# A change to a kernel

A Trainium2 kernel in Tile. Each change is traced through the code before it is run; then its result is given, and at the end why.

## The inputs

From the reference program:

~~~python
D_MODEL = 1024
BATCH = 1
SEQ = 2048
DEPTH = 1
N_MEM = 256
D_MIX = D_MODEL
RET_WIDTH = D_MIX // 2
RET_HEADS = 4
RET_HEAD_DIM = RET_WIDTH // RET_HEADS
POOL_WIDTH = D_MIX - RET_WIDTH
POOL_WINDOWS = (2, 4, 8, 16)
POOL_GROUP = POOL_WIDTH // len(POOL_WINDOWS)
IN_COLS = 4 * RET_WIDTH + POOL_WIDTH
CHUNK = 128
ROPE_BASE = 10000.0
XA_HEADS = 4
XA_HEAD_DIM = D_MODEL // XA_HEADS
D_FF = ((8 * D_MODEL // 3 + 255) // 256) * 256
CONV_WIDTH = 3
EPS = 1e-6
kernel_name = "hybrid_retention_pool_trunk"
_drawn_inputs = setup_inputs
def setup_inputs(seed: int = 0) -> dict:
    key = jax.random.key(seed)
    ks = jax.random.split(key, 24)
    def nrm(k, shape, scale):
        return jax.random.normal(k, shape, jnp.float32) * scale
    L = DEPTH
    x = nrm(ks[0], (BATCH, SEQ, D_MODEL), 1.0)
    mem = nrm(ks[1], (BATCH, N_MEM, D_MODEL), 1.0)
    offs = jax.random.randint(ks[2], (BATCH, 1), 0, 1024, dtype=jnp.int32)
    positions = (offs + jnp.arange(SEQ, dtype=jnp.int32)[None, :]).astype(jnp.int32)
    return {
        "x": x,
        "mem": mem,
        "positions": positions,
        "mix_norm_g": 1.0 + nrm(ks[3], (L, D_MODEL), 0.02),
        "w_in": nrm(ks[4], (L, D_MODEL, IN_COLS), D_MODEL ** -0.5),
        "ret_gn_g": 1.0 + nrm(ks[5], (L, RET_WIDTH), 0.02),
        "pool_w": nrm(ks[6], (L, len(POOL_WINDOWS), POOL_GROUP, POOL_GROUP), POOL_GROUP ** -0.5),
        "pool_scale": 0.5 + nrm(ks[7], (L, POOL_WIDTH), 0.1),
        "w_out": nrm(ks[8], (L, D_MIX, D_MODEL), (2.0 * D_MIX) ** -0.5),
        "xa_norm_g": 1.0 + nrm(ks[9], (L, D_MODEL), 0.02),
        "mem_norm_g": 1.0 + nrm(ks[10], (D_MODEL,), 0.02),
        "xa_wq": nrm(ks[11], (L, D_MODEL, D_MODEL), D_MODEL ** -0.5),
        "xa_wkv": nrm(ks[12], (L, D_MODEL, 2 * D_MODEL), D_MODEL ** -0.5),
        "xa_wo": nrm(ks[13], (L, D_MODEL, D_MODEL), (2.0 * D_MODEL) ** -0.5),
        "ffn_norm_g": 1.0 + nrm(ks[14], (L, D_MODEL), 0.02),
        "ffn_w_up": nrm(ks[15], (L, D_MODEL, 2 * D_FF), D_MODEL ** -0.5),
        "ffn_conv_w": nrm(ks[16], (L, CONV_WIDTH, 2 * D_FF), CONV_WIDTH ** -0.5),
        "ffn_conv_b": nrm(ks[17], (L, 2 * D_FF), 0.01),
        "ffn_w_down": nrm(ks[18], (L, D_FF, D_MODEL), (2.0 * D_FF) ** -0.5),
        "final_norm_g": 1.0 + nrm(ks[19], (D_MODEL,), 0.02),
    }
def setup_inputs(seed=0):
    import zlib
    import numpy as np
    out = dict(_drawn_inputs(seed))
    spreads = {}
    factors = {'mix_norm_g': 4.544,
     'ret_gn_g': 8.0,
     'xa_norm_g': 8.0,
     'mem_norm_g': 8.0,
     'ffn_norm_g': 15.086,
     'ffn_conv_b': 30.091,
     'final_norm_g': 8.057}
    for name, (base, spread) in spreads.items():
        noise = np.random.default_rng([zlib.crc32(name.encode()), seed]).standard_normal(out[name].shape)
        drawn = base * np.exp(spread * noise) if base else spread * noise
        out[name] = __import__('jax').numpy.asarray(drawn.astype(out[name].dtype))
    for name, factor in factors.items():
        out[name] = (out[name] * factor).astype(out[name].dtype)
    return out
~~~

## The kernel

This version passes the check below. Parts that the changes do not touch are left out, as marked.

~~~python
import math
from contextlib import ExitStack, nullcontext
import concourse.bass as bass
import concourse.tile as tile
from concourse import mybir
from concourse._compat import with_exitstack
F32 = mybir.dt.float32
F32R = mybir.dt.float32r
I32 = mybir.dt.int32
AF = mybir.ActivationFunctionType
ALU = mybir.AluOpType
AX = mybir.AxisListType
P = 128
D = 1024
KT = D // P
SEQ = 2048
NMEM = 256
T = 1024
SUB = 512
NB = SEQ // T
NS = T // SUB
HEADS = 4
DFF = 2816
NF = DFF // P
# ... lines 25 to 56 left out
    def take(self, n=1):
        best = self.oldest(n)
        assert best is not None, "no room"
        i = best[1]
        for j in range(n):
            del self.freed[i + j]
        return Region(self, i, n)
# ... lines 64 to 67 left out
        at = arena.base + first * w
# ... lines 69 to 81 left out
    def take(self, n=1):
        fits = [(a.oldest(n), at) for at, a in enumerate(self.arenas) if a.oldest(n) is not None]
        assert fits, "no room"
        return self.arenas[min(fits)[1]].take(n)
# ... lines 86 to 91 left out
    def take(self, most=99):
        i = next(i for i in self.freed if i < most)
        self.freed.remove(i)
        r = self.one[i].take()
        r.back = lambda: self.freed.append(i)
        return r
@with_exitstack
def trunk(ctx, tc, xT, memT, pos, w_qkgu, w_v, wkv, wqT, wo, wout_r, wout_p, poolT, w_up, w_dn, vecs, consts, outT):
    nc = tc.nc
    pe, act, dve, pool, sp = nc.tensor, nc.scalar, nc.vector, nc.gpsimd, nc.sync
    cp = ctx.enter_context(tc.tile_pool(name="cp", bufs=1))
# ... lines 103 to 110 left out
    X = G[:, : 2 * KT * T].rearrange("p (j t) -> p j t", t=T)
# ... lines 112 to 115 left out
    B = Joined(Arena(G, 16 * T, 12, T), new_e(F32R))
# ... lines 117 to 120 left out
    R = cp.tile([P, 3 * T], F32, tag="R", name="R")
    Q = cp.tile([P, 3 * T], F32R, tag="Q", name="Q")
    S = [new_s(F32, j) for j in range(2)]
    raws = Places([(R, j * T) for j in range(3)] + [(r, 0) for r in S], T)
    prs = Places([(Q, j * T) for j in range(3)], T)
    vc = cp.tile([P, vecs.shape[1]], F32, tag="vecs", name="vecs")
    cs_t = cp.tile([P, consts.shape[1]], F32, tag="consts", name="consts")
# ... lines 128 to 134 left out
    pscale, gng = vec(4), vec(4)
# ... lines 136 to 140 left out
    def cst(n):
        nonlocal o
        o += n
        return cs_t[:, o - n : o]
    ident, one = cst(P), cst(1)
    dmat = [cst(P) for _ in range(HEADS)]
    xi, xi2, zeta = cst(HEADS), cst(HEADS), cst(HEADS)
    invf, half_pi, icnt = cst(1), cst(1), cst(16)
    lg = [math.log1p(-(2.0 ** (-5 - h))) for h in range(HEADS)]
# ... lines 150 to 157 left out
    state = cp.tile([P, HEADS, P], F32, tag="state", name="state")
    halo = cp.tile([P, 2 * NF, 2], F32, tag="halo", name="halo")
# ... lines 160 to 181 left out
    def tt(eng, out, a, b, op):
        return eng.tensor_tensor(out=out, in0=a, in1=b, op=op)
# ... lines 184 to 189 left out
    def bcast(v, n):
        return v.rearrange("p (a o) -> p a o", o=1).to_broadcast([P, v.shape[1], n])
    def split(src, hi, lo, g=None, kept=False):
        if g is None:
            one = act.activation(hi, src, AF.Copy)
            two = tt(dve, lo, src, hi.bitcast(F32), ALU.subtract)
        else:
            one = act.activation(hi, src, AF.Identity, scale=g)
            two = stt(lo, src, g, hi.bitcast(F32), ALU.mult, ALU.subtract)
        if kept:
            tc.keep_in_program_order(one)
        if kept == "both":
            tc.keep_in_program_order(two)
    def passes(ps, lhs, rhs, start, stop, more=False):
        (lh, ll), (rh, rl) = lhs, rhs
        pe.matmul(ps, lh, rh, start=start, stop=False, skip_group_check=more)
        pe.matmul(ps, lh, rl, start=False, stop=False, skip_group_check=more)
        latest[0] = pe.matmul(ps, ll, rh, start=False, stop=stop, skip_group_check=more)
    def new_raw():
        r = raws.take()
        r.free()
        return r.f
    def new_pair():
        r = prs.take()
        r.free()
        return r.r.rearrange("p (i n) -> p i n", i=2)
    def pairs(raw):
        out = []
        for h in range(2):
            r = raw[h] if isinstance(raw, list) else raw[:, h * SUB : (h + 1) * SUB]
            pr = new_pair()
            split(r, pr[:, 0], pr[:, 1])
# ... lines 222 to 226 left out
        for _ in range(3):
# ... lines 228 to 234 left out
    turned, chained = [], []
    latest = [None]
    def finish():
        for _ in behind[0]:
            pass
    def unit(raw, rhs, evac, order=range(KT)):
        units([raw if isinstance(raw, list) else pairs(raw)], rhs, [evac], order, lambda k: k)
    def units(weights, rhs, evacs, order, at):
        ps = [[single() if NS * n + s == 5 else mmps() for s in range(NS)] for n, _ in enumerate(weights)]
# ... lines 244 to 257 left out
    def load_tile(src, room=None):
        raw = new_raw() if room is None else room.f
        fetched[0] = sp.dma_start(raw, src.rearrange("p k n -> p (k n)"))
        return raw
# ... lines 262 to 264 left out
        ps = aux()
# ... lines 266 to 273 left out
    def spread(y, outs, keep=True, late=False):
# ... lines 275 to 278 left out
        at = 0
        one_pair = prs.take() if late else None
        for out in outs:
# ... lines 282 to 284 left out
            for i, v in enumerate((yh.bitcast(F32), yl)):
                di = d.r[:, i * SUB : i * SUB + n * P]
                last = tt(dve, di.rearrange("p (a b) -> p a b", a=n), ident.rearrange("p (o b) -> p o b", o=1).to_broadcast([P, n, P]), bcast(v[:, at : at + n], P), ALU.mult)
# ... lines 288 to 292 left out
            act.activation(out, ps, AF.Copy)
            at += n
        return last
    def spread_steps(y, outs):
# ... lines 297 to 301 left out
        for s in range(len(outs)):
            ds.append(prs.take())
            for i, v in enumerate((yh.bitcast(F32), yl)):
                di = ds[s].r[:, i * SUB : (i + 1) * SUB]
                tt(dve, di.rearrange("p (a b) -> p a b", a=n), ident.rearrange("p (o b) -> p o b", o=1).to_broadcast([P, n, P]), bcast(v[:, s * n : (s + 1) * n], P), ALU.mult)
        for _ in range(4):
            yield
        for out, d in zip(outs, ds):
            ps = aux()
            with tc.issue_after(latest[0].ins):
# ... lines 312 to 314 left out
            act.activation(out, ps, AF.Copy)
    def squares(k, src, s_ap, eng=dve, kept=False, bank=False):
        if k == 0:
            one = act.activation(s_ap, src, AF.Square)
        elif bank:
            q = auxp.tile([P, SUB], F32, tag="aux", name=nm("aux"))
            one = act.activation(q, src, AF.Square)
            tt(eng, s_ap, s_ap, q, ALU.add)
        else:
            q = TT.take()
            m = src.shape[-1]
            one = act.activation(q.f[:, :m], src, AF.Square)
            tt(eng, s_ap, s_ap, q.f[:, :m], ALU.add)
            q.free()
        if kept:
            tc.keep_in_program_order(one)
    def folded_weights():
# ... lines 332 to 336 left out
        own = [prs.take() for _ in range(2)]
# ... lines 338 to 345 left out
        memory, first = [raws.take() for _ in range(2)], new_raw()
        for q in range(4):
            to = memory[q // 2].f[:, q % 2 * SUB : (q % 2 + 1) * SUB].rearrange("p (k m) -> p k m", m=NMEM)
            sp.dma_start(to, memT.rearrange("(k p) m -> p k m", p=P)[:, 2 * q : 2 * q + 2])
            if q < 2:
                sp.dma_start(first[:, q * SUB : (q + 1) * SUB], wkv[0][:, 4 * q : 4 * q + 4].rearrange("p k n -> p (k n)"))
        second = load_tile(wkv[1])
        tc.keep_in_program_order(act.activation(warm.f[:, P : 2 * P], warm.f[:, :P], AF.Identity))
        lead = mmps()
        for _ in range(9):
# ... lines 356 to 361 left out
        def wide_pair(raw, parts=1):
            u, w = wide(), T // parts
            for i in range(parts):
                split(raw[:, i * w : (i + 1) * w], *(r[:, i * w : (i + 1) * w] for r in u))
            return u
        def row_pair(src):
            raw = new_raw()
            sp.dma_start(raw, src)
            return wide_pair(raw)
        u0 = wide()
        for k in range(KT):
            h, j = divmod(k, 4)
            split(memory[h].f[:, j * NMEM : (j + 1) * NMEM], mh[:, k], ml[:, k], memg[:, k : k + 1], kept="both")
            if k in (0, 3):
                at = slice(k // 3 * SUB, (k // 3 + 1) * SUB)
                split(first[:, at], u0[0][:, at], u0[1][:, at], kept="both")
# ... lines 378 to 380 left out
        def memory_norm():
            for r in memory:
                tc.keep_in_program_order(act.activation(r.f, r.f, AF.Square))
# ... lines 384 to 399 left out
        def keys(n):
            project(n)
            if n == 1:
                sp.dma_start(cs_t, consts)
                memory_norm()
            if n % 2:
# ... lines 406 to 409 left out
                split(v, kp4[:, n - 1 : n + 1, 0], kp4[:, n - 1 : n + 1, 1])
# ... lines 411 to 413 left out
        def memory_values(n):
            project(KT + n)
            if n % 2:
                split(bank[0].rearrange("p (n m) -> p n m", n=2), vp4[:, n - 1 : n + 1, 0], vp4[:, n - 1 : n + 1, 1])
# ... lines 418 to 429 left out
        def score_weights(h):
            dp = [row_pair(wqT[(2 * h + dt) * P : (2 * h + dt + 1) * P, :]) for dt in range(2)]
            for k2 in range(KT // 2):
                ps = mmps()
                for j in range(2):
                    for dt in range(2):
                        k = 2 * k2 + j
                        passes(ps[:, j * NMEM : (j + 1) * NMEM], [r[:, k * P : (k + 1) * P] for r in dp[dt]],
                               (kp4[:, 2 * h + dt, 0], kp4[:, 2 * h + dt, 1]), dt == 0, dt == 1)
                t = result()
                for j in range(2):
                    k = 2 * k2 + j
                    act.activation(t.f[:, j * NMEM : (j + 1) * NMEM], ps[:, j * NMEM : (j + 1) * NMEM], AF.Identity, scale=xag[:, k : k + 1])
                keep(Md[h // 2, 2 * k2 : 2 * k2 + 2, :, (h % 2) * NMEM : (h % 2 + 1) * NMEM].rearrange("k p m -> p k m"), t, 2)
            if h == HEADS - 1:
                other_places((3, 4), [(G, kk.arena.base + (kk.first + i) * T) for i in (0, 2)])
        def output_weights(h):
            dp = [row_pair(wo[(2 * h + dt) * P : (2 * h + dt + 1) * P, :]) for dt in range(2)]
            for nh in range(2):
                for mt in range(2):
                    ps = mmps()
                    for dt in range(2):
                        lh = [vp4[:, 2 * h + dt, i, mt * P : (mt + 1) * P] for i in range(2)]
                        passes(ps, lh, [r[:, nh * SUB : (nh + 1) * SUB] for r in dp[dt]], dt == 0, dt == 1)
                    t = result()
                    act.activation(t.f, ps, AF.Identity, scale=rn[:, mt : mt + 1])
                    keep(tiles4(VWd, nh, 2 * h + mt), t, 4)
# ... lines 457 to 471 stand in the diff
                ps = mmps()
                lh = [pw.r[:, i * SUB + g * P : i * SUB + (g + 1) * P] for i in range(2)]
                passes(ps, lh, [r[:, nh * SUB : (nh + 1) * SUB] for r in u], True, True)
                t = result()
                act.activation(t.f, ps, AF.Copy)
                keep(tiles4(WPd, nh, g), t, 4)
            if g == 3:
                pw.free()
        def none_left():
            mp.free()
# ... lines 482 to 491 stand in the diff
        for s in range(NS):
            out.append(TT.take())
            fetched[0] = sp.dma_start(out[s].f[:, :SUB], xT[k * P : (k + 1) * P, b * T + s * SUB : b * T + (s + 1) * SUB])
        return out
    def load_x(k, s_acc, got):
        for s in range(NS):
            r = got[s].f[:, :SUB]
            split(r, *xpair(k, s), mixg[:, k : k + 1], kept=True)
            squares(k, r, s_acc[s].f[:, :SUB], kept=True)
            got[s].free()
    def load_x_wide(k, total):
        r = total if k == 0 else raws.take()
        f = r.f
        tc.keep_in_program_order(sp.dma_start(f, xT[k * P : (k + 1) * P, :T]))
        split(f, X[:, 2 * k], X[:, 2 * k + 1], mixg[:, k : k + 1], kept="both")
        tc.keep_in_program_order(act.activation(f, f, AF.Square))
        if k:
            tc.keep_in_program_order(tt(dve, total.f, total.f, f, ALU.add))
            r.free()
    def rope_tables(b):
        tau, r20, r8, inv_tau = _two_pi_parts()
        pt = TT.take()
        pi = pt.f[:, :SUB].bitcast(I32)
        for s in range(NS):
            at = b * T + s * SUB
            sp.dma_start(pi[64 * s : 64 * s + 64], pos[0:1, at : at + SUB].to_broadcast([64, SUB]))
# ... lines 518 to 520 left out
        def rnd(out, src, grid):
            m = 1.5 * 2.0 ** (23 + grid)
            ts(dve, out, src, m, ALU.add, -m, ALU.add)
# ... lines 524 to 537 left out
        def turns(out, src):
            m = 1.5 * 2.0**23
            ts(dve, out, src, inv_tau, ALU.mult, m, ALU.add)
# ... lines 541 to 560 left out
        act.activation(sm, n, AF.Sin, bias=half_pi, scale=-1.0)
        N_.free()
        yield S_, B2
    def stored_tables(b):
# ... lines 565 to 567 left out
        act.activation(minus.f[:, :SUB], got[1].f[:, :SUB], AF.Copy, scale=-1.0)
        for i, r in enumerate((*got, minus)):
            sp.dma_start(rope_d[i], r.f[:, :SUB])
            r.free()
    def value_weights(kp, where=None):
        raw = new_raw()
        sp.dma_start(raw.rearrange("p (k n) -> p k n", k=2), w_v[2 * kp : 2 * kp + 2].rearrange("k p n -> p k n"))
        u = (B if where is None else B.arenas[where]).take(2)
        for i in range(2):
            r = raw[:, i * SUB : (i + 1) * SUB]
            split(r, u.r[:, i * T : i * T + SUB], u.r[:, i * T + SUB : (i + 1) * T])
        return u
    def values(rn, wp, step, v):
        v4 = v.f.rearrange("p (h c d) -> p h c d", h=HEADS, c=KT)
        for t0 in range(0, KT, 2):
# ... lines 583 to 590 left out
            for t in (t0, t0 + 1):
                act.activation(v4[:, :, t], ps[t - t0].rearrange("p (h d) -> p h d", h=HEADS), AF.Identity, scale=rn()[:, t : t + 1])
# ... lines 593 to 595 left out
    def retention(b, h, qkg, v):
# ... lines 597 to 602 left out
        class Half:
# ... lines 604 to 607 left out
            def scores(self):
# ... lines 609 to 616 left out
                act.activation(self.kn.f[:, :SUB], kt, AF.Identity, scale=zeta[:, h : h + 1])
# ... lines 618 to 641 left out
            def scaled(self, rr):
                for c in range(4):
                    act.activation(col(self.kn.f, c), col(self.y, c), AF.Identity, scale=rr[:, 4 * self.s + c : 4 * self.s + c + 1])
# ... lines 645 to 654 left out
        with tc.issue_after(latest[0].ins) if h == HEADS - 1 else nullcontext():
# ... lines 656 to 669 left out
        chained.append(ts(dve, rr, rr, xi[:, h : h + 1], ALU.mult))
# ... lines 671 to 674 left out
        if h == HEADS - 1:
            yield
        c.mixed()
    def add_residual(b, n, s_acc, got=None, acc=None):
        def evac(s, ps):
# ... lines 680 to 682 left out
            if got is not None:
                split(d, *xpair(n, s))
# ... lines 685 to 689 left out
    def attention(sums, beside, pace):
        scl, nscl = (smp.tile([P, 8], F32, tag="scl", name=nm("scl"), bufs=2) for _ in range(2))
        low, high, far = B.arenas[0].take(KT), B.arenas[0].take(KT // 2), B.arenas[1].take(KT // 2)
        tables = [low, None, new_z(F32R).take(KT)]
        prob = [([high, far], [high.r, far.r]), ([low], [low.r[:, : 4 * T], low.r[:, 4 * T :]])]
        def load_m(hp):
            out = mw[hp]
            for kp in range(KT // 2):
                raw = new_raw()
                fetched[0] = sp.dma_start(raw.rearrange("p (k n) -> p k n", k=2), Md[hp, 2 * kp : 2 * kp + 2].rearrange("k p n -> p k n"))
                if hp == 0 and kp == 0:
                    out += [(pr[:, 0], pr[:, 1]) for pr in pairs(raw)]
                    yield
                    continue
                for i in range(2):
                    u = tables[2 * hp].r[:, (2 * kp + i) * T : (2 * kp + i + 1) * T]
                    split(raw[:, i * SUB : (i + 1) * SUB], u[:, :SUB], u[:, SUB:], kept=hp == 1)
                    out.append((u[:, :SUB], u[:, SUB:]))
                yield
        def turn(pt, t, e):
            tp = aux()
            for j in range(4):
                pe.transpose(tp[:, j * P : (j + 1) * P], e.f[:, j * P : (j + 1) * P], ident)
            hi, lo = (r.rearrange("p (k t) -> p k t", t=T)[:, :, t * P : (t + 1) * P] for r in pt[1])
            turned.append(act.activation(hi, tp.rearrange("p (k t) -> p k t", k=4), AF.Copy))
# ... lines 715 to 720 stand in the diff
        more_m = load_m(1)
        late = []
        for i in range(2 * KT):
            hp, t = divmod(i, KT)
            ps = mmps()
            for k in range(KT):
                x2 = [X[:, 2 * k + j, t * P : (t + 1) * P] for j in range(2)]
                passes(ps, x2, mw[hp][k], k == 0, k == KT - 1)
            if i == 0:
                rn, _, _ = norm_tables(sums, wide=False)
                ts(dve, scl, rn, 1.0 / 16.0, ALU.mult)
                ts(dve, nscl, rn, -1.0 / 16.0, ALU.mult)
            mx, sm = small(2), small(2)
            dve.reduce_max(out=mx, in_=ps.rearrange("p (h m) -> p h m", h=2), axis=AX.X)
            ts(dve, mx, mx, nscl[:, t : t + 1], ALU.mult)
            e = TT.take()
            for j in range(2):
                act.activation(e.f[:, j * NMEM : (j + 1) * NMEM], ps[:, j * NMEM : (j + 1) * NMEM], AF.Exp,
                               bias=mx[:, j : j + 1], scale=scl[:, t : t + 1], accum_out=sm[:, j : j + 1])
            dve.reciprocal(sm, sm)
            for j in range(2):
                ej = e.f[:, j * NMEM : (j + 1) * NMEM]
                ts(dve, ej, ej, sm[:, j : j + 1], ALU.mult)
            if len(late) == 2:
                turn(*late.pop(0))
# ... lines 746 to 759 left out
    def weight_sums():
# ... lines 761 to 763 left out
        for at, (k0, n) in enumerate(ROUNDS):
            jobs += [((w_dn[2 * j], w_dn[2 * j + 1]), k0, n, Dd[at, j]) for j in range(KT // 2)]
        def sums(w, k0, n, to):
            a11, a12, a21, a22 = (block(w, i // 2, i % 2, k0, n) for i in range(4))
            d = [to[i][:, : n * P] for i in range(4)]
# ... lines 769 to 779 left out
        live, jobs, at = [], [sums(*j) for j in jobs], 0
        others = len(jobs) - columns
        while jobs or live:
# ... lines 783 to 785 left out
            here, there = halo[:, at % 32], halo[:, 40]
            tc.keep_in_program_order(act.activation(here, cs_t[:, P : P + 2], AF.Copy))
            turn = pool.tensor_copy(there, here)
            with tc.issue_after(turn.ins):
# ... lines 790 to 792 left out
    class Round:
        def __init__(self, src, n, groups):
            self.src, self.n, self.groups = src, n, groups
    def right(i, j, h):
        at = (4 * i + j) * T + h * SUB
        return G[:, at : at + SUB]
    def low(x, hi, lo, how):
        if how == "copy":
            t = aux()[:, : x.shape[-1]]
            act.activation(t, x, AF.Copy)
            x = t
        tt(dve, lo, x, hi.bitcast(F32), ALU.subtract)
    def combining(rd, i, j, kept=False):
        r = TT.take()
        x = r.f[:, :SUB]
        sp.dma_start(x, rd.src(i, j))
# ... lines 809 to 811 left out
        one = act.activation(hi, x, AF.Copy, scale=-1.0 if i == 2 else 1.0)
        if kept:
            tc.keep_in_program_order(one)
# ... lines 815 to 827 left out
    def send(to, aps):
        for i, a in aps.items():
            sp.dma_start(to[i], a)
# ... lines 831 to 838 left out
    class Member:
        def __init__(self, w, sums, k0, halves):
            self.n = halves
            part = lambda g, h: block(w, g, h, k0, halves)
            own = [sums[i][:, : halves * P] for i in range(4)]
            self.loads = [part(0, 0), own[2], own[1], part(0, 1), own[0], own[3], part(1, 1)]
            self.raw = {}
        def fetch(self, i):
            r = raws.take()
            fetched[0] = sp.dma_start(r.f[:, : self.n * P], self.loads[i])
            self.raw[i] = r
        def high(self, i, pr):
            w = self.n * P
            p2 = pr.r.rearrange("p (i n) -> p i n", i=2)
            act.activation(p2[:, 0, :w], self.raw[i].f[:, :w], AF.Copy)
            return p2[:, 0, :w], p2[:, 1, :w]
        def low(self, i, hi, lo):
            low(self.raw[i].f[:, : self.n * P], hi, lo, self.how[i])
            self.raw.pop(i).free()
# ... lines 858 to 867 left out
    class Up(Member):
# ... lines 869 to 878 left out
        def evac(self, i, ps):
# ... lines 880 to 887 left out
            else:
                act.activation(d, ps, AF.Copy)
            if i > 4:
                pending.extend(self.conv(i - 5))
        def conv(self, g):
            f = self.f + g * NF
            src = self.val if g else self.gate
            a = src.f[:, EDGE - 2 :]
            def one():
                until_room(CC, 1)
                self.c[g] = CC.take()
                if self.b:
                    pool.tensor_copy(a[:, :2], halo[:, f])
                else:
                    pool.tensor_copy(halo[:, f], a[:, T:])
                act.activation(self.c[g].f, a[:, 2:], AF.Identity, bias=cb[:, f : f + 1], scale=cw[2][:, f : f + 1])
# ... lines 904 to 906 left out
            def three():
                c = self.c[g].f
                stt(c, a[:, :T], cw[0][:, f : f + 1], c)
                src.free()
            def four():
                act.activation(self.c[0].f, self.c[0].f, AF.Silu)
            def five():
# ... lines 914 to 918 left out
                to = Gd[self.b, at]
                def store():
                    send(to, {3: one, 5: two} if second else {0: one, 7: two})
# ... lines 922 to 925 left out
                def pair():
# ... lines 927 to 931 left out
                    sp.dma_start(b12, to[7])
                    sp.dma_start(b11, to[0])
                    todo = sums_of(b11, b12, one, two, t)
                    def keep():
                        send(to, {4: t, 1: b12, 2: b11, 6: one})
# ... lines 937 to 943 left out
    class Down(Member):
# ... lines 945 to 949 left out
        def residual(self, q):
# ... lines 951 to 953 left out
            sp.dma_start(t.f[:, :SUB], Xd[self.b, 2 * self.j + q // 2][:, s * SUB : (s + 1) * SUB])
# ... lines 955 to 959 left out
        def evac(self, i, ps):
# ... lines 961 to 969 left out
            elif self.at == 0 and i in (0, 1, 2, 6):
                act.activation(four[:, q], ps, AF.Copy, scale=-1.0 if q > 1 else 1.0)
# ... lines 972 to 987 left out
            def gain(q):
                n = 2 * self.j + q // 2
                act.activation(four[:, q], four[:, q], AF.Identity, scale=fing[:, n : n + 1])
            def out(q):
# ... lines 992 to 1002 left out
                if self.b + 1 < NB:
                    after(2, lambda: sp.dma_start(Yd[n][:, s * SUB : (s + 1) * SUB], v))
# ... lines 1005 to 1014 left out
            if closing:
# ... lines 1016 to 1021 left out
                total = sums[half(self.b, q)].f[:, :SUB]
                for t, g in squared[:2]:
                    g()
                    tt(dve, total, total, t.f[:, :SUB], ALU.add)
# ... lines 1026 to 1056 left out
    class Ending:
        def __init__(self, b, s):
            self.b, self.s = b, s
        def factors(self, rest=None, room=None):
# ... lines 1061 to 1071 left out
            act.activation(t, ps, AF.Sqrt, bias=eps, scale=1.0 / D)
# ... lines 1073 to 1082 left out
        def scaled(self, ns, parts=1):
            at = self.b * T + self.s * SUB
            for n in ns:
# ... lines 1086 to 1090 left out
                (act if self.s and n % 2 else sp).dma_start(outT[n * P : (n + 1) * P, at : at + SUB], v)
    def wide_norm(y, halves, rb):
# ... lines 1093 to 1097 left out
        for s in halves:
            d = prs.take()
            for i, v in enumerate((yh.bitcast(F32), yl)):
                di = d.r[:, i * SUB : (i + 1) * SUB]
                tt(dve, di.rearrange("p (a b) -> p a b", a=n), ident.rearrange("p (o b) -> p o b", o=1).to_broadcast([P, n, P]), bcast(v[:, s * n : (s + 1) * n], P), ALU.mult)
# ... lines 1103 to 1107 left out
            act.activation(rb[s].f[:, :SUB], ps, AF.Copy)
# ... lines 1109 to 1114 left out
        for _ in wide_norm(y, range(NS), rb):
            yield
    def last_norm(b, n, s, rb):
        t = TT.take()
        v = t.f[:, :SUB]
        def scale():
# ... lines 1121 to 1124 left out
        def store():
            sp.dma_start(outT[n * P : (n + 1) * P, b * T + s * SUB : b * T + (s + 1) * SUB], v)
            t.free()
        sp.dma_start(v, Yd[n][:, s * SUB : (s + 1) * SUB])
        after(2, scale)
# ... lines 1130 to 1139 left out
        for _ in range(99):
# ... lines 1141 to 1158 left out
    def run(rds):
# ... lines 1160 to 1184 left out
        def fill():
            lows()
            if len(made) < len(items) and prs.room():
                m, i = items[len(made)][2:]
                while i not in m.raw:
                    fetch()
                made.append(prs.take())
                highs.append((m, i, *m.high(i, made[-1])))
            while fetches and raws.room():
# ... lines 1194 to 1201 left out
        for at, (rd, g, m, i) in enumerate(items):
            clock[0] = at
            if at == len(items) - 24:
                dve.memset(eps, EPS)
                tc.keep_in_program_order(act.activation(phalo[:, 0, 1:2], eps, AF.Sqrt))
# ... lines 1207 to 1249 left out
        at = i * 2 * T + j * SUB
        return z.f[:, at : at + SUB]
    def quarter_sums(b, t1, t2, z):
        def load(j):
            out = []
            for k in (j, j + 4):
                out.append(new_raw())
                sp.dma_start(out[-1], xT[k * P : (k + 1) * P, b * T : (b + 1) * T])
# ... lines 1258 to 1260 left out
        for j in range(KT // 2):
            x11, x12, x21, x22 = ahead.pop(0)
            d3, d4 = part_of(z, 0, j), part_of(z, 1, j)
            g1, g2 = mixg[:, j : j + 1], mixg[:, j + 4 : j + 5]
            r = TT.take()
            t = r.f[:, :SUB]
            tc.keep_in_program_order(act.activation(t, x12, AF.Identity, scale=g1))
            tc.keep_in_program_order(tt(dve, x12, x11, x12, ALU.subtract))
            split(x12, *fourth(t1, j), g1)
            yield
            stt(d3, x22, g2, t, ALU.mult, ALU.subtract)
            stt(x11, x11, g1, d3, ALU.mult, ALU.add)
            negated(x11, *fourth(t2, j))
            yield
            stt(d4, x21, g2, x11, ALU.mult, ALU.subtract)
            r.free()
            if j + 2 < KT // 2:
                ahead.append(load(j + 2))
            yield
    def negated(src, hi, lo):
        act.activation(hi, src, AF.Copy, scale=-1.0)
        stt(lo, src, -1.0, hi.bitcast(F32), ALU.mult, ALU.subtract)
    def head_projections(b, v, rb, t1, t2, z, got):
        nonlocal raws, prs
        rooms = [(R, 0), (R, T), (R, 2 * T), None, (S[1], 0)]
        rooms = [(rooms[i][0], rooms[i][1] + h * SUB) for i in raws.freed for h in range(1 if i == 2 else 2) if i != 3]
        raws = Places(rooms, SUB)
        side = Arena(R, 5 * SUB, 1, SUB).take().f
# ... lines 1289 to 1294 stand in the diff
        def turned_sums():
            for j in range(KT // 2):
                split(part_of(z, 0, j), *fourth(t3, j))
                yield
            z.free(0, 2)
            yield from scaled_tables()
        def scaled_tables():
            out = Z.take(2)
            tables.append(out)
            for to, half in ((0, 0), (0, 1), (2, 0), (1, 1)):
                p, i = slice(64 * half, 64 * half + 64), min(to, 1)
                sp.dma_start(out.f[p, i * T : (i + 1) * T].rearrange("p (s c) -> p s c", s=NS), rope_d[to].rearrange("(s p) c -> p s c", s=NS))
            yield
            yield
            for j in range(KT // 2):
# ... lines 1310 to 1315 stand in the diff
                    tt(dve, d, d, rb[s].f[:, :SUB], ALU.mult)
                yield
        def operand(i, j):
            if i in (1, 2, 4):
                return fourth({1: t1, 2: t2, 4: t3}[i], j)
            return xpair(j + (4 if i in (3, 5) else 0), int(i in (5, 6)))
        def pool_steps(g, d):
            for s in range(NS):
                while TT.room() < (3 if g else 2):
                    yield
                u, *bufs = [TT.take() for _ in range(3 if g else 2)]
                own = d.f[:, s * SUB : (s + 1) * SUB]
                tt(dve, u.f[:, 16 : 16 + SUB], own, rb[s].f[:, :SUB], ALU.mult)
                dve.tensor_copy(u.f[:, 0:16], phalo[:, g])
                dve.tensor_copy(phalo[:, g], u.f[:, SUB : SUB + 16])
                src, lo = u, 1
                for i in range(g + 1):
                    if i % 2 == 0:
                        yield
                    sh = 1 << i
                    to = bufs[i % 2]
                    tt(dve, to.f[:, lo : 16 + SUB], src.f[:, lo : 16 + SUB], src.f[:, lo - sh : 16 + SUB - sh], ALU.add)
                    src = to
                    lo += 2 * sh
                cur, m = u.f[:, 16 : 16 + SUB], src.f[:, 16 : 16 + SUB]
                w = 2 << g
                if b == 0 and s == 0:
                    tt(dve, m[:, :w], m[:, :w], icnt[:, :w], ALU.mult)
                    ts(dve, m[:, w:], m[:, w:], 1.0 / w, ALU.mult)
                    tt(dve, own, m, cur, ALU.subtract)
                else:
                    stt(own, m, 1.0 / w, cur, ALU.mult, ALU.subtract)
# ... lines 1348 to 1351 left out
        class Heads(Member):
# ... lines 1353 to 1357 left out
                both_gates = all(n // 4 == 2 for n in self.groups)
                self.acc = []
                for n in self.groups:
                    if n // 4 == 2:
                        gates[n % 4] = None if both_gates else [TT.take() for _ in range(NS)]
                    if n // 4 == 2 and not both_gates:
                        self.acc.append([g.f[:, :SUB] for g in gates[n % 4]])
                    else:
                        r = place()
                        self.acc.append([r.f[:, q * SUB : (q + 1) * SUB] for q in range(NS)])
                        outs[n] = r
            def high(self, i, pr):
                hi, lo = pr.r[:, :SUB], pr.r[:, SUB:]
                one = act.activation(hi, self.raw[i].f, AF.Copy)
                if self is members[0]:
                    tc.keep_in_program_order(one)
                return hi, lo
            def evac(self, i, ps):
                role, q = ((0, 0), (1, 1), (0, 1), (0, 0), (1, 1), (0, 1), (1, 0))[i]
                d = self.acc[role][q]
                if (role, q) == (1, 0):
                    self.final(role, q, d, ps)
                elif (role, q) in self.seen:
                    tt(dve, d, d, ps, ALU.subtract if role else ALU.add)
# ... lines 1382 to 1388 stand in the diff
                        tt(dve, out, a, m, ALU.mult)
                    else:
                        dve.scalar_tensor_tensor(out=out, in0=a, scalar=-1.0, in1=m, op0=ALU.mult, op1=ALU.mult)
                n = self.groups[role]
                kind, h = divmod(n, 4)
                if kind < 2:
# ... lines 1395 to 1401 stand in the diff
                elif kind == 2:
                    if gates[h] is None:
                        gates[h] = [None] * NS
                    if gates[h][q] is None:
                        gates[h][q] = TT.take()
                    g = gates[h][q].f[:, :SUB]
                    times(g, src, rb[q].f[:, :SUB])
                    act.activation(g, g, AF.Silu)
                    if n in outs and all(gates[h]):
                        outs.pop(n).free()
                else:
                    if src is not d:
                        act.activation(d, src, AF.Copy, scale=-1.0)
                    self.ended.append(n)
                    if self.ended.count(n) == NS:
                        todo.append(pool_steps(h, outs[n]))
        class Late:
            def __init__(self, n, h):
                r, p = wout_r[n], WPd[n]
                self.parts = ((0, r[:, 2:3]), (1, p[:, 0:2]), (3, r[:, 3:4])) if h else ((0, p[:, 2:4]), (2, r[:, 0:2]))
                self.raw, self.ahead = {}, not h
            def fetch(self, i):
                r = raws.take()
                for at, w in self.parts:
                    fetched[0] = sp.dma_start(r.f.rearrange("p (k c) -> p k c", c=P)[:, at : at + w.shape[1]], w)
                self.raw[i] = r
            def high(self, i, pr):
                hi, lo = pr.r[:, :SUB], pr.r[:, SUB:]
                one = act.activation(hi, self.raw[i].f, AF.Copy)
                if self.ahead:
                    tc.keep_in_program_order(one)
                return hi, lo
            def low(self, i, hi, lo):
                low(self.raw[i].f, hi, lo, "")
                self.raw.pop(i).free()
        def settle(last=False):
            ready.sort(key=lambda r: r[1].arena is not far)
            first = [r for r in ready if r[0] not in (3, 5)]
            if first and pieces.oldest(2):
                k, d = first[0]
                u = pieces.take(2)
                to = [u.r[:, :T], u.r[:, T:]]
            elif last and ready:
                k, d = ready[0]
                if k == 3:
                    u, to = None, [X[:, 2 * KT - 2], X[:, 2 * KT - 1]]
                else:
                    assert far.room() == 4
                    B.arenas[1] = new_e(F32R)
                    u = B.arenas[1].take(2)
                    to = [u.r[:, :T], u.r[:, T:]]
            else:
                return
            ready.remove((k, d))
            for s in range(NS):
                split(d.f[:, s * SUB : (s + 1) * SUB], *(r[:, s * SUB : (s + 1) * SUB] for r in to))
            d.free()
            mix[k] = (u, to)
# ... lines 1460 to 1464 left out
        own = len(items)
# ... lines 1466 to 1470 left out
        def fill():
# ... lines 1472 to 1474 left out
            if len(made) < len(items) and prs.room():
                m, i = items[len(made)]
                while i not in m.raw:
                    fetch()
                made.append(prs.take())
                highs.append((m, i, *m.high(i, made[-1])))
            while fetches and raws.room():
                fetch()
        def step():
            if todo and next(todo[0], True) is not None:
                todo.pop(0)
        while True:
            yield
            if got:
                break
            fill()
        pieces, far = B.arenas[0], new_e(F32)
        t3 = pieces.take(4)
        todo.append(turned_sums())
        for at, (m, i) in enumerate(items[:own]):
            while len(made) <= at or highs:
                fill()
            if m.acc is None:
                m.begun()
            ps = gathered(m, i, False)
            pr = made[at].r.rearrange("p (i n) -> p i n", i=2)
            for j in range(KT // 2):
# ... lines 1502 to 1507 stand in the diff
                    step()
            next(behind[0], None)
            with tc.issue_after(chained[-1].ins) if m is members[-1] and len(chained) == HEADS else nullcontext():
                step()
                step()
            next(under[0], None)
# ... lines 1514 to 1527 stand in the diff
        while ready:
            settle(True)
        assert all(u is not None for u in mix) and far.room() == 4
        got.append(mix)
        for at in range(own, len(items)):
            while len(made) <= at or highs:
                fill()
            yield made[at].r.rearrange("p (i n) -> p i n", i=2)
            made[at].free()
            fill()
        S[0] = new_s(F32, 0)
        raws = Places([(R, j * T) for j in range(3)] + [(r, 0) for r in S], T)
        prs = Places([(Q, j * T) for j in range(3)], T)
    def rows_norm(s_acc):
        rn = smp.tile([P, 8], F32, tag="rn", name=nm("rn"), bufs=3)
        dve.tensor_copy(rn, stats([r.f[:, : r.f.shape[1] // SUB * SUB] for r in s_acc]))
        for r in s_acc:
            r.free()
        return rn
    def norm_tables(s_acc, wide=True, late=False):
        rn = rows_norm(s_acc)
        rb, last = [], None
        if wide:
            rb = [TT.take() for _ in range(NS)]
            last = spread(rn, [r.f[:, :SUB] for r in rb], late=late)
        return rn, rb, last
    def normed_tiles(b, j, q, rb, kept=False):
        for i, v in enumerate(q):
            n, s = j + 4 * (i // 2), i % 2
            one = stt(v, v, ffng[:, n : n + 1], rb[s].f[:, :SUB], ALU.mult, ALU.mult)
            if kept:
                tc.keep_in_program_order(one)
# ... lines 1560 to 1573 left out
    def fetch_tiles(b, j):
        x = [TT.take() for _ in range(4)]
        for i, r in enumerate(x):
            sp.dma_start(r.f[:, :SUB], Xd[b, j + 4 * (i // 2)][:, i % 2 * SUB : (i % 2 + 1) * SUB])
        return x
    def first_tiles(own):
        rb = [TT.take() for _ in range(NS)]
        spread(own[0], [r.f[:, :SUB] for r in rb], late=True)
        yield
        for j in range(KT // 2):
            x = fetch_tiles(0, j)
            yield
            yield from normed_tiles(0, j, [r.f[:, :SUB] for r in x], rb, True)
            for r in x:
                r.free()
    def later_tiles(b, j, rb):
        x = fetch_tiles(b, j)
        steps = normed_tiles(b, j, [r.f[:, :SUB] for r in x], rb)
        def step():
            if next(steps, True) is None:
                after(2, step)
            else:
                for r in x:
                    r.free()
        after(2, step)
# ... lines 1599 to 1609 stand in the diff
        if n in (24, 25):
            wv.append(value_weights(len(wv), 1))
        if n > 23:
            next(under[0], None)
    rb = [TT.take() for _ in range(NS)]
    normed, tables0 = (rn, rb), stored_tables(0)
    behind[0] = spread_steps(rn, [r.f[:, :SUB] for r in rb])
    raws = Places([(R, j * T) for j in range(3)] + [(r, 0) for r in S], T)
    slow[0], paced[0], spacing[0] = False, True, 1
    for b in range(NB):
        t1, t2 = (B.arenas[0].take(4) for _ in range(2))
        v, z = Z.take(4), Z.take(4)
        more_sums = quarter_sums(b, t1, t2, z)
        next(more_sums)
        got, place = [], [0]
        heads = head_projections(b, v, normed[1], t1, t2, z, got)
        def between():
            next(behind[0], None)
            if b == 0:
                next(under[0], None)
                for _ in range(2):
                    next(tables0, None)
            place[0] += 1
            for _ in range(2 if place[0] > 2 else 1):
                next(more_sums, None)
# ... lines 1635 to 1640 left out
        values(lambda: normed[0], wv, between, v)
# ... lines 1642 to 1664 left out
        for n in range(first, KT):
            raw = new_raw()
            sp.dma_start(raw[:, :SUB], wout_r[n].rearrange("p k c -> p (k c)"))
            fetched[0] = sp.dma_start(raw[:, SUB:], WPd[n].rearrange("p k c -> p (k c)"))
            got, ahead = ahead, fetch_x(b, n + 1) if n + 1 < KT else None
            unit(raw, mixed, add_residual(b, n, xs, got=got))
        for u, _ in mix:
            if u is not None:
                u.free()
        beside = stored_tables(b + 1) if b + 1 < NB else first_tiles(own)
# ... lines 1675 to 1677 left out
        for _ in beside:
# ... lines 1679 to 1688 left out
        def opening(room, wv):
# ... lines 1690 to 1692 left out
            for kp in range(KT // 2):
                with tc.issue_after(fetched[0].ins):
                    wv.append(value_weights(kp))
                if kp:
                    yield
        def fetch_acc(n):
            acc.append(Z.take())
            sp.dma_start(acc[n].f, Xd[b, n])
        fetch_acc(0)
        for n in range(KT):
# ... lines 1703 to 1707 left out
            with tc.issue_after(turned[10].ins) if n < 2 else nullcontext():
                weights = pairs(load_tile(VWd[n]))
            if n == KT - 1 and b + 1 < NB:
                finish()
                wv = []
                behind[0] = opening(prob[0][0], wv)
# ... lines 1714 to 1728 left out
        if b + 1 < NB:
            normed, own = [None, [], None], []
            for u in acc:
                u.free()
            def norms(xs, nxt, normed, own):
                yield
                with tc.issue_after(latest[0].ins):
# ... lines 1736 to 1740 left out
                with tc.issue_after(latest[0].ins):
                    own.append(rows_norm(xs))
                yield
            behind[0] = norms(xs, nxt, normed, own)
    for _ in under[0]:
        pass
    both[0] = False
    raws = Places([(R, j * SUB) for j in range(6)] + [(r, j * SUB) for r in S for j in range(2)], SUB)
    prs = Places([(Q, j * T) for j in range(3)] + [(B.arenas[1].t, j * T) for j in range(4)], T)
# ... lines 1750 to 1764 left out
    for a in (state.rearrange("p h n -> p (h n)"), cs_t[:, P + 1 : P + 1 + SUB]):
# ... lines 1766 to 1779 left out
_INS = ["xT", "memT", "pos", "w_qkgu", "w_v", "wkv", "wqT", "wo", "wout_r", "wout_p", "poolT", "w_up", "w_dn", "vecs", "consts"]
def _constants():
    import numpy as np
    lg = np.log1p(-(2.0 ** (-5 - np.arange(HEADS)))).astype(np.float32).astype(np.float64)
# ... lines 1784 to 1787 left out
    for h in range(HEADS):
# ... lines 1789 to 1800 left out
def _layout(inputs):
# ... lines 1802 to 1809 left out
    r = HEADS * P
    per = [cols(a[n].reshape(-1)) for n in ("mix_norm_g", "xa_norm_g", "mem_norm_g", "ffn_norm_g", "final_norm_g", "pool_scale", "ret_gn_g")]
    per += [cols(a["ffn_conv_w"][0, j]) for j in range(3)] + [cols(a["ffn_conv_b"][0])]
    got = {
# ... lines 1814 to 1823 left out
        "poolT": a["pool_w"][0].transpose(0, 2, 1),
# ... lines 1825 to 1842 left out
~~~

## The check

Each version is built for the chip and then run in the instruction-level simulator with its race detector on. The run must end, and the outputs must be finite and agree with the reference within bounds. A version can fail by a data race, a semaphore race, a deadlock, NaN or inf, wrong values, a read of memory that it has not written, or a refusal by the build. The simulator fills memory that was never written with NaN and refuses most reads of bytes that still belong to an earlier tile. Tile gives a tile its slot at its first write; tiles of one tag take their slots in the order in which the code first writes them, while other ready work may be reordered; a deadlock over slots is found when the kernel is built.

## Change 1, to the kernel above

~~~diff
--- before.py
+++ after.py
@@ -457,15 +457,15 @@
             if h == HEADS - 1:
                 vv.free()
         pool_pair = []
+        def pool_factors():
+            raw = new_raw()
+            r3 = raw[:, :SUB].rearrange("p (g c) -> p g c", g=4)
+            sp.dma_start(r3, poolT.rearrange("g p c -> p g c"))
+            pw = prs.take()
+            tt(dve, r3, r3, bcast(pscale, P), ALU.mult)
+            split(raw[:, :SUB], pw.r[:, :SUB], pw.r[:, SUB:])
+            pool_pair.append(pw)
         def pool_weights(g):
-            if g == 0:
-                raw = new_raw()
-                r3 = raw[:, :SUB].rearrange("p (g c) -> p g c", g=4)
-                sp.dma_start(r3, poolT.rearrange("g p c -> p g c"))
-                pw = prs.take()
-                tt(dve, r3, r3, bcast(pscale, P), ALU.mult)
-                split(raw[:, :SUB], pw.r[:, :SUB], pw.r[:, SUB:])
-                pool_pair.append(pw)
             pw = pool_pair[0]
             u = row_pair(wout_p[g])
             for nh in range(2):
@@ -482,10 +482,12 @@
             for r in own:
                 r.free()
         K, V, M, O, W = keys, memory_values, score_weights, output_weights, pool_weights
-        for f, *a in ((K, 0), (K, 1), (K, 2), (K, 3), (K, 4), (K, 5), (K, 6), (M, 0), (K, 7), (V, 0), (M, 1), (V, 1), (V, 2), (M, 2),
-                      (V, 3), (V, 4), (O, 0), (M, 3), (V, 5), (O, 1), (V, 6), (V, 7), (O, 2), (W, 0), (W, 1), (O, 3), (W, 2), (W, 3),
+        for f, *a in ((K, 0), (K, 1), (K, 2), (K, 3), (K, 4), (K, 5), (K, 6), (K, 7), (V, 0), (M, 0), (V, 1), (M, 1), (V, 2), (V, 3),
+                      (M, 2), (O, 0), (V, 4), (M, 3), (V, 5), (V, 6), (O, 1), (V, 7), (O, 2), (W, 0), (W, 1), (O, 3), (W, 2), (W, 3),
                       (none_left,)):
             f(*a)
+            if f is M and a[0] == 3:
+                pool_factors()
             yield
     def fetch_x(b, k):
         out = []
@@ -715,6 +717,7 @@
             tt(dve, lo, tp.rearrange("p (k t) -> p k t", k=4), hi.bitcast(F32), ALU.subtract)
             e.free()
         turned.clear()
+        tc.keep_in_program_order(act.activation(halo[:, 39], halo[:, 38], AF.Exp))
         mw = [[], []]
         for _ in load_m(0):
             pass
@@ -1289,6 +1292,7 @@
         prs.freed.append(len(prs.one))
         prs.one.append(Arena(new_s(F32R, 0), 0, 1, T))
         chained.clear()
+        read = [None]
         todo, ready, mix, gates, outs, tables = [], [], [None] * KT, {}, {}, []
         def place():
             return Z.take() if Z.room() else far.take()
@@ -1310,6 +1314,9 @@
                 negated(part_of(z, 1, j), *xpair(j, 1))
                 yield
             z.free(2, 2)
+            if b == 0:
+                for _ in range(4):
+                    yield
             for i in range(2):
                 for s in range(NS):
                     d = out.f[:, i * T + s * SUB : i * T + (s + 1) * SUB]
@@ -1382,7 +1389,7 @@
                     self.final(role, q, d, d)
                 else:
                     self.seen.add((role, q))
-                    act.activation(d, ps, AF.Copy, scale=-1.0 if role else 1.0)
+                    read[0] = act.activation(d, ps, AF.Copy, scale=-1.0 if role else 1.0)
             def final(self, role, q, d, src):
                 def times(out, a, m):
                     if src is d:
@@ -1395,7 +1402,7 @@
                     cs, cols = tables[0], slice(q * SUB, (q + 1) * SUB)
                     c, sn = cs.f[:, cols], cs.f[:, T + q * SUB : T + (q + 1) * SUB]
                     for to, at in ((slice(0, 64), slice(64, 128)), (slice(64, 128), slice(0, 64))):
-                        act.activation(side[to], src[at], AF.Copy, scale=1.0 if src is d else -1.0)
+                        read[0] = act.activation(side[to], src[at], AF.Copy, scale=1.0 if src is d else -1.0)
                     tt(dve, side, side, sn, ALU.mult)
                     times(d, src, c)
                     tt(dve, d, d, side, ALU.add)
@@ -1502,6 +1509,9 @@
                 passes(ps, [pr[:, h, j * P : (j + 1) * P] for h in range(2)], operand(i, j), j == 0 and i in (0, 1, 3), j == KT // 2 - 1, i != 3)
             made[at].free()
             m.evac(i, ps)
+            with tc.issue_after(read[0].ins):
+                if at > own - 6:
+                    settle()
             fill()
             if at == own - 3:
                 for _ in range(5):
@@ -1514,14 +1524,12 @@
             if m is members[-1]:
                 if i in (1, 2, 4):
                     (t1, t2, t3)[(1, 2, 4).index(i)].free()
-                with tc.issue_after(chained[-1].ins) if len(chained) == HEADS else nullcontext():
-                    if at >= own - 6:
-                        settle()
             if at % 7 == 6 and m.groups[0] < 4:
                 finish()
                 behind[0] = kept(m.groups[0])
                 if m is members[-2]:
                     tables.pop().free()
+        settle()
         finish()
         while todo:
             step()
@@ -1599,11 +1607,11 @@
     under[0], spacing[0] = weight_sums(), 2
     raws = Places([(R, j * T) for j in range(3)] + [(r, 0) for r in S] + [(Z.t, j * T) for j in range(5)], T)
     results = Places([(Z.t, 5 * T + j * SUB) for j in range(6)], SUB)
-    wv, total, x_at = [], raws.take(), (2, 4, 6, 8, 10, 12, 18, 19)
+    wv, total, x_at = [], raws.take(), (5, 7, 8, 10, 12, 13, 18, 19)
     for n, _ in enumerate(folded_weights()):
         if n in x_at:
             load_x_wide(x_at.index(n), total)
-        if n == 21:
+        if n == 22:
             rn = rows_norm([total])
         if n in (22, 23):
             wv.append(value_weights(len(wv), 0))
~~~

### Trace

1. The diff, hunk by hunk.
- H1: the `g == 0` block of `pool_weights` becomes `pool_factors()`. It touches one `raws` place, one `prs` place `pw`, `poolT`, `pscale`, `pool_pair`.
- H2: the K/V/M/O order changes, and `pool_factors()` runs after `(M, 3)`. It touches `kp4`, `vp4`, `rn`, `Md`, `VWd`.
- H3: a new `act.activation(halo[:, 39], halo[:, 38], AF.Exp)` in `attention`, kept in program order.
- H4: a new list `read = [None]`.
- H5: four extra yields in `scaled_tables` for `b == 0`.
- H6, H7: `read[0]` records two existing activations.
- H8: `settle()` after `m.evac` for `at > own - 6`, under `tc.issue_after(read[0].ins)`.
- H9: the old `settle()` block goes; one `settle()` follows the loop.
- H10: `x_at` changes; `rows_norm` moves from n = 21 to 22.

2. H1 and H2, `pool_factors`. Is `pool_pair[0]` filled before `W`? `(M, 3)` is entry 17, `(W, 0)` entry 23, so yes. `pscale` is a slice of `vc`; its load is left out. `pw` is now held from entry 17 to `pw.free()` at `(W, 3)`. `prs` has 3 places, `own` takes 2, `pw` takes the third, so nothing else may take from `prs` in entries 17 to 27. `row_pair` uses `wide()`, whose body is left out. `rows_norm` at n = 22 calls `stats`, also left out. At n = 21 it formerly ran with one place free, and at n = 22 none is. Whether `stats` takes from `prs` is not printed; the printed takers are `new_pair`, `spread`, `spread_steps`, `wide_norm` and the fills. `value_weights` takes `new_raw()` and `B`, not `prs`. This point stays open on unprinted lines.

3. H2, writers before readers. `score_weights(h)` reads `kp4[:, 2h]` and `kp4[:, 2h + 1]`, written by `keys(n)` at odd n. All eight K entries now precede `(M, 0)`. `output_weights(h)` reads `vp4[:, 2h + dt]`, written at `memory_values(2h + 1)`. Entries: V1 = 10 before O0 = 15, V3 = 13 before O1 = 20, V5 = 18 before O2 = 22, V7 = 21 before O3 = 25. The list still has 28 entries plus `none_left`. `other_places` at M3 takes over `kk` at entry 17, as before (old list: M3 also entry 17), after the last read of `kp4`. Each reader follows its writer.

4. H3, who writes `halo[:, 38]`? `halo` is `[P, 2 * NF, 2]` = `[128, 44, 2]` F32, so indices 38 and 39 are in bounds; SBUF fp32 in and out is legal for ScalarE. The printed writers:
- `weight_sums`: `here, there = halo[:, at % 32], halo[:, 40]`, which covers indices 0 to 31 and 40.
- `conv.one`: `pool.tensor_copy(halo[:, f], a[:, T:])` when `self.b` is 0, with `f = self.f + g * NF`. Index 38 is `self.f` = 16, g = 1.

`conv` belongs to `Up`, driven by `run(rds)`. The printed `for b in range(NB)` loop holds projections, the output weights and attention. After it come `for _ in under[0]` and the new `raws` and `prs` for `run`, so the FFN rounds are traced after both calls of `attention`. Inside the loop `first_tiles` only prepares normed tiles.

5. H3, continued. Could a clearing write cover index 38? The existing code writes `halo[:, f]` at b = 0 and reads it only `if self.b`, so it needs no zeroing, and no memset of `halo` is printed. Lines 160 to 181, after its allocation, are left out. The `weight_sums` pattern writes `here` from `cs_t` before `pool` reads it, and the other dummy activations use written sources: `dve.memset(eps, EPS)` precedes `act.activation(phalo[:, 0, 1:2], eps, AF.Sqrt)`. The new dummy has no such write. On the printed lines, at b = 0 the activation reads 8 bytes per partition, offsets 304 to 311 of `halo`, that no instruction has written.

6. H3, what follows. `halo` has its slot already, since `weight_sums` writes it from the first phase on; `cp` has `bufs=1` and tag `halo`, so the bytes belong to no earlier tile that is printed. The simulator fills them with NaN. The Trainium skill, ScalarE: Activation LUTs, states that exp maps NaN to NaN, so `halo[:, 39]` becomes NaN. Does it reach an output? Index 39 is `self.f` = 17, g = 1, written by `pool.tensor_copy(halo[:, f], a[:, T:])` at b = 0 before its read at b = 1; Tile orders that write after the activation. The outputs stay clean. The fault is therefore the read itself, of memory the kernel has not written, which the check lists as a failure. It happens on every schedule, at the first `attention`, and again at b = 1. The NaN is its consequence. The neighbours on ScalarE are the splits of `load_m(0)`; they share no bytes with `halo`.

7. H4, H6, H7, H8. Is `read[0]` still `None` at `read[0].ins`? At `at = 0`, i = 0 gives `(role, q) = (0, 0)`, which is not `(1, 0)` and not yet in `seen`. The branch between is cut off by the hunk, but it calls `final` for a later index. The `else` sets `read[0]`, so the attribute exists from the first trip. The edge points from later-traced splits to an earlier-traced activation, so by itself it closes no cycle.

8. H8 and H9, `settle`. The last member holds items own-7 to own-1, with i in the order 0, 2, 4, 6, 1, 3, 5. `t1`, `t2`, `t3` are freed at i = 1, 2, 4. Before, `settle` ran at i = 1 to 6 after the frees: six calls. Now it runs at i = 4, 6, 1, 3 and 5 before that trip's free, plus once after the loop: six calls. At i = 4 the four places of `t2` are free, at i = 6 also `t3`, at i = 3 also `t1`. `pieces.oldest(2)` guards the take, and `while ready: settle(True)` clears the rest. The removed `issue_after(chained[-1].ins)` is a NoSync ordering edge; data waits come from Tile's access tracking. The assert `far.room() == 4` depends on `ready` contents built in left-out lines.

9. H5. The yields come after `z.free(2, 2)` and before the multiplications by `rb[s]`. They delay the tables by four `step()` calls at b = 0. `final` reads `tables[0]` first at i = 3 of member 0 or later. With two or more steps a trip, plus those in left-out lines 1502 to 1507, the count cannot be formed. If `final` were traced before the scaling, values would be wrong; the deciding lines are left out.

10. H10. `load_x_wide` runs k = 0 to 7 at n = 5, 7, 8, 10, 12, 13, 18, 19. `total` is first written at n = 5 and complete at n = 19, before `rows_norm` at 22. `mixg` comes from `vc`. At n = 22 `rows_norm` precedes `value_weights`, and `rn` is first used after the loop. The order holds.

11. Weighing. Steps 2, 8 and 9 leave possible build or value faults that rest on unprinted lines. Step 6 is certain on the printed lines: `halo[:, 38]` has no writer before the new Exp. The NaN it yields lands in a cell overwritten before use, so the forecast is a failure by a read of unwritten memory, with a NaN report on the way as the next candidate.

Verdict before the run: it reads memory that it has not written, or goes out of bounds (chance of passing: 25 in 100).

### Result

The version read memory that it had not written, or went out of bounds.

~~~text
RuntimeError: Attempt to read data for sbuf tensor halo_94 (id: 17) accessed memory that's uninitialized
~~~

## Trying a fix

Steps 5 and 6 found this fault: `halo_94` is the tile `halo`, and the uninitialized bytes are `halo[:, 38]`, the source of the new Exp. A repair must give that activation written, finite input; `cs_t[:, P : P + 2]`, already read so in `weight_sums`, serves.

~~~diff
--- before.py
+++ after.py
@@ -718,5 +718,5 @@
             e.free()
         turned.clear()
-        tc.keep_in_program_order(act.activation(halo[:, 39], halo[:, 38], AF.Exp))
+        tc.keep_in_program_order(act.activation(halo[:, 39], cs_t[:, P : P + 2], AF.Exp))
         mw = [[], []]
         for _ in load_m(0):
~~~

`cs_t` is loaded from `consts` in `keys(1)`, long before `attention`, and has the same two-column shape, so the early Exp stays and reads written bytes. `halo[:, 39]` is overwritten by `conv` before its value matters. No place or tile is added. The remaining risk is a second fault hidden so far: room in `prs`, the moved `settle()`, or the delayed `scaled_tables`, all resting partly on left-out lines. Chance of passing: 82 in 100.

The patched version passed the check.

The run confirms that the read of unwritten bytes is gone and that nothing hidden behind it fails the check; a chip was not tried. The patch removes the read itself: the early Exp keeps its place and its target, and only its source changes. By the printed code the outputs would be the same without it, since the result of the Exp is never used. It gives up nothing of the change. The printed code shows no second place to mend. The room in `prs`, the moved `settle()` and the delayed `scaled_tables` passed together and were not tested alone.

## Why change 1 failed

The check decides the case: this read of memory that the version has not written stops the run, whatever becomes of the result. Before the change these cells were safe because the printed code read `halo[:, f]` only `if self.b`, after `conv` had written it at b = 0.

By the printed code a chip would not be harmed (not run): the stale result lands in `halo[:, 39]`, which `conv` overwrites at b = 0 before its read at b = 1, so only the checker objects.

The trace in hindsight. Steps 4 to 6 decided it and hold. Step 5 rested on left-out lines after the allocation of `halo`; the message shows that they hold no such write. Step 6 says "The simulator fills them with NaN" and follows that NaN into `halo[:, 39]`; the run stopped at the read, so that path was not run. Step 7 misplaces the cut: "The branch between is cut off by the hunk", but no line is left out there: the hunk's first line, `self.final(role, q, d, d)`, directly follows the `tt` in the printed `elif`; its finding holds. Step 9 wrongly speaks of "left-out lines 1502 to 1507": they stand in the diff and add steps only at `at == own - 3`; what is left out is the order of the members. The doubts of steps 2, 8 and 9 (`prs` room, `far.room() == 4`, delayed tables) rested on left-out lines; the patched version has those hunks, so none fails the check.

To carry over. When a change adds an instruction that reads on-chip memory, even one whose result is never used, list the writers of the bytes it reads and confirm that each byte has been written before it through the same tile; here a source already loaded, `cs_t`, passes as the input of the Exp where an unwritten cell of the partly written `halo` does not.
